# A change to a kernel

A Trainium2 kernel in Tile. Each change is traced through the code before it is run; then its result is given, and at the end why.

## The inputs

From the reference program:

~~~python
D_MODEL = 1024
BATCH = 1
SEQ = 1024
DEPTH = 1
DEC_BATCH = 1
DEC_SEQ = 32
PAST_LEN = 1024
CHUNK = 64
Q_BLOCK = 128
N_HEADS_A = D_MODEL // 256
HEAD_DIM_A = 64
V_DIM_A = 2 * HEAD_DIM_A
QK_WIDTH = N_HEADS_A * 2 * HEAD_DIM_A
WIDTH_A = N_HEADS_A * V_DIM_A
WIDTH_B = D_MODEL - WIDTH_A
A_COLS = 2 * QK_WIDTH + WIDTH_A
IN_COLS = A_COLS + 2 * WIDTH_B
CONV_WIDTH = 31
CONV_PAD = CONV_WIDTH - 1
D_FF = 4 * D_MODEL
N_BUCKETS = 32
MAX_DISTANCE = 128
EPS = 1e-6
NEG_INF = -1e30
kernel_name = 'hymba_diffattn_conformer_stream_step'
_drawn_inputs = setup_inputs
def setup_inputs(seed: int = 0) -> dict:
    key = jax.random.key(seed)
    ks = jax.random.split(key, 24)
    n = jax.random.normal
    f = jnp.float32
    H = N_HEADS_A
    return {
        'x_prompt': n(ks[0], (BATCH, SEQ, D_MODEL), f),
        'x_sample': n(ks[1], (DEC_BATCH, DEC_SEQ, D_MODEL), f),
        'cache_k': n(ks[2], (DEPTH, DEC_BATCH, PAST_LEN, H, 2 * HEAD_DIM_A), f),
        'cache_v': n(ks[3], (DEPTH, DEC_BATCH, PAST_LEN, H, V_DIM_A), f),
        'state_conv': 0.5 * n(ks[4], (DEPTH, DEC_BATCH, CONV_PAD, WIDTH_B), f),
        'rel_bias': 0.5 * n(ks[5], (N_BUCKETS, H), f),
        'ln1_g': 1.0 + 0.05 * n(ks[6], (DEPTH, D_MODEL), f),
        'w_in': n(ks[7], (DEPTH, D_MODEL, IN_COLS), f) * D_MODEL ** -0.5,
        'lambda_q1': 0.1 * n(ks[8], (DEPTH, HEAD_DIM_A), f),
        'lambda_k1': 0.1 * n(ks[9], (DEPTH, HEAD_DIM_A), f),
        'lambda_q2': 0.1 * n(ks[10], (DEPTH, HEAD_DIM_A), f),
        'lambda_k2': 0.1 * n(ks[11], (DEPTH, HEAD_DIM_A), f),
        'subln_g': 1.0 + 0.05 * n(ks[12], (DEPTH, V_DIM_A), f),
        'w_dw': n(ks[13], (DEPTH, CONV_WIDTH, WIDTH_B), f) * CONV_WIDTH ** -0.5,
        'b_dw': 0.02 * n(ks[14], (DEPTH, WIDTH_B), f),
        'conv_ln_g': 1.0 + 0.05 * n(ks[15], (DEPTH, WIDTH_B), f),
        'conv_ln_b': 0.02 * n(ks[16], (DEPTH, WIDTH_B), f),
        'w_out': n(ks[17], (DEPTH, WIDTH_A + WIDTH_B, D_MODEL), f) * (WIDTH_A + WIDTH_B) ** -0.5,
        'ln2_g': 1.0 + 0.05 * n(ks[18], (DEPTH, D_MODEL), f),
        'w_up': n(ks[19], (DEPTH, D_MODEL, D_FF), f) * D_MODEL ** -0.5,
        'w_down': n(ks[20], (DEPTH, D_FF, D_MODEL), f) * D_FF ** -0.5,
        'ln_f_g': 1.0 + 0.05 * n(ks[21], (D_MODEL,), f),
    }
def setup_inputs(seed=0):
    import zlib
    import numpy as np
    out = dict(_drawn_inputs(seed))
    spreads = {}
    factors = {'lambda_k1': 8.0, 'lambda_q2': 8.0, 'b_dw': 4.026, 'conv_ln_b': 7.218}
    for name, (base, spread) in spreads.items():
        noise = np.random.default_rng([zlib.crc32(name.encode()), seed]).standard_normal(out[name].shape)
        drawn = base * np.exp(spread * noise) if base else spread * noise
        out[name] = __import__('jax').numpy.asarray(drawn.astype(out[name].dtype))
    for name, factor in factors.items():
        out[name] = (out[name] * factor).astype(out[name].dtype)
    return out
~~~

## The kernel

This version passes the check below. Parts that the changes do not touch are left out, as marked.

~~~python
from collections import deque
from contextlib import ExitStack
import concourse.bass as bass
import concourse.tile as tile
from concourse import mybir
from concourse._compat import with_exitstack
F32 = mybir.dt.float32
F32R = mybir.dt.float32r
AF = mybir.ActivationFunctionType
ALU = mybir.AluOpType
AX = mybir.AxisListType
P = 128
D = 1024
KC = D // P
NT = 1024
NS = 32
TOK = NT + NS
H = 4
HD = 64
VD = 128
WB = 512
DFF = 4096
CW = 31
PAD = CW - 1
EPS = 1e-6
BIG = 1e30
LAM_INIT = 0.2
HT, GW = TOK // 2, TOK // 4
GRP = ((0, 256), (256, 272), (528, 272), (800, 256))
TT = [(P * j, P) for j in range(8)] + [(NT, NS)]
XSET = ((0, 1), (2, 3, 4), (5, 6), (7, 8))
AGRP = ((0, 384), (384, 384), (768, 288))
ORDER, ATT_RATE = "a0b1cd23", 3
LN_RATE, LN_AT, TAIL_RATE = 2, 69, 1
C_ID, C_SC, C_M, C_CUT, C_J, C_OH, C_SS, C_END = 0, 128, 192, 194, 0, 128, 512, 640
@with_exitstack
def hybrid_step(ctx: ExitStack, tc: tile.TileContext, t):
    nc = tc.nc
    PS = bass.MemoryType.PSUM
    cp = ctx.enter_context(tc.tile_pool(name="cp", bufs=1))
    bigp = ctx.enter_context(tc.tile_pool(name="bigp", bufs=8))
    tTp = ctx.enter_context(tc.tile_pool(name="tTp", bufs=2))
    act = [ctx.enter_context(tc.tile_pool(name=f"act{i}", bufs=4)) for i in range(2)]
    pps = ExitStack()
    psS = pps.enter_context(tc.tile_pool(name="psS", bufs=2, space=PS))
    psM = pps.enter_context(tc.tile_pool(name="psM", bufs=2, space=PS))
    psT = pps.enter_context(tc.tile_pool(name="psT", bufs=2, space=PS))
    dram = ctx.enter_context(tc.tile_pool(name="dram", bufs=1, space=bass.MemoryType.DRAM))
    dma = nc.sync.dma_start
# ... lines 50 to 52 left out
    def split(pool, raw, kc, n, eng=None):
        hi = pool.tile([P, kc, n], F32R, tag="whi", name="whi")
        nc.scalar.activation(hi[:], raw, AF.Copy)
        lo = pool.tile([P, kc, n], F32R, tag="wlo", name="wlo")
        (eng or nc.vector).tensor_tensor(lo[:], raw, hi[:].bitcast(F32), ALU.subtract)
        return hi, lo
    def load_block(w, c0, ks=range(KC), eng=None, early=False):
        r = {}
        rp, rt = (tTp, "tT") if early else (rawp, "raw")
        for q in range(0, len(ks), 4):
            kk = ks[q : q + 4]
            n = len(kk)
            raw = rp.tile([P, 4, P], F32, tag=rt, name="raw")
            dma(raw[:, :n], w[P * kk[0] : P * kk[0] + P * n, c0 : c0 + P].rearrange("(c p) n -> p c n", p=P))
            hi, lo = split(wp, raw[:, :n], n, P, eng)
            for c, k in enumerate(kk):
                r[k] = (hi[:, c, :], lo[:, c, :])
        return r
    def products(out, w, ks, cols, xh, xl, k_outer=False):
        seq = [(a, b, k) for a, b in ((0, xh), (0, xl), (1, xh)) for k in ks]
        if k_outer:
            seq.sort(key=lambda e: ks.index(e[2]))
        for i, (a, b, k) in enumerate(seq):
            nc.tensor.matmul(out, w[k][a][:, cols], b[k], start=i == 0, stop=i == len(seq) - 1)
    bg = deque()
    def tick(n):
        for _ in range(n):
            if bg:
                bg.popleft()()
    cst = cp.tile([P, C_CUT], F32, tag="cst", name="cst")
    mhalf = cp.tile([P, 4], F32, tag="mhalf", name="mhalf")
    ones = cp.tile([P, 1], F32, tag="ones", name="ones")
# ... lines 85 to 87 left out
    def act_tiles(nm):
        return [
            [[act[th].tile([P, 4, HT], F32R, tag="q", name=f"{nm}{p}{kh}{th}") for th in range(2)] for kh in range(2)]
            for p in "hl"
        ]
    def act_groups(hi, lo):
        return [
            [[a[k // 4][c0 // HT][:, k % 4, c0 % HT : c0 % HT + n] for k in range(KC)] for a in (hi, lo)]
            for c0, n in GRP
        ]
    def act_cols(a, k, c0, n):
        r = []
        for th in range(2):
            b0, b1 = max(c0, HT * th), min(c0 + n, HT * th + HT)
            if b0 < b1:
                r.append((a[k // 4][th][:, k % 4, b0 - HT * th : b1 - HT * th], b0 - c0, b1 - b0))
        return r
    x2 = [None] * KC
    ph1 = ExitStack()
    accp = ph1.enter_context(tc.tile_pool(name="accp", bufs=1))
    up_ = ph1.enter_context(tc.tile_pool(name="up", bufs=2))
    w4 = ph1.enter_context(tc.tile_pool(name="w4", bufs=5))
    w2 = ph1.enter_context(tc.tile_pool(name="w2", bufs=4))
    vp = ph1.enter_context(tc.tile_pool(name="vp", bufs=2))
    ldp = ph1.enter_context(tc.tile_pool(name="ldp", bufs=2))
    stp = ph1.enter_context(tc.tile_pool(name="stp", bufs=2))
    d0p = ph1.enter_context(tc.tile_pool(name="d0p", bufs=1))
    rawp = ph1.enter_context(tc.tile_pool(name="rawp", bufs=2))
    wp = ph1.enter_context(tc.tile_pool(name="wp", bufs=4))
    sm = ph1.enter_context(tc.tile_pool(name="sm", bufs=4))
    def small_params():
        cs2 = tTp.tile([P, C_END], F32, tag="tT", name="cs2")
        dma(cs2[:], t["cst2"])
        rows = tTp.tile([P, 640], F32, tag="tT", name="rows")
# ... lines 122 to 127 left out
        st = ldp.tile([P, WB], F32, tag="ld", name="st")
        dma(st[0:PAD, :], t["state_conv"][0, 0])
        ps = psT.tile([P, 512], F32, tag="tp", name="pprm")
# ... lines 131 to 134 left out
        pcol = cp.tile([P, 21], F32, tag="pcol", name="pcol")
# ... lines 136 to 138 left out
        wdw = cp.tile([P, 4, 48], F32, tag="wdw", name="wdw")
# ... lines 140 to 144 left out
        st2 = cp.tile([P, 4, 32], F32, tag="st2", name="st2")
# ... lines 146 to 148 left out
        lq = w2.tile([P, 4, HD], F32, tag="w2", name="lq")
        for i, nm in enumerate(("lambda_q1", "lambda_k1", "lambda_q2", "lambda_k2")):
            dma(lq[:, i, :], t[nm].broadcast_to([P, HD]))
        ld = sm.tile([P, 4], F32, tag="ld", name="ld", bufs=1)
# ... lines 153 to 157 left out
        neglam = cp.tile([P, 2], F32, tag="neglam", name="neglam")
# ... lines 159 to 163 left out
        rb = sm.tile([32, H], F32, tag="rb", name="rb", bufs=1)
        dma(rb[:], t["rel_bias"])
        pb = psT.tile([P, 512], F32, tag="tp", name="pbv")
        nc.tensor.matmul(pb[0:H, 0:384], rb[:], cs2[0:32, C_OH : C_OH + 384], start=True, stop=True)
        bv = w2.tile([H, 384], F32, tag="w2", name="bv")
        nc.vector.tensor_copy(bv[:], pb[0:H, 0:384])
        bvd = dram.tile([H, 384], F32, tag="bvd", name="bvd")
        dma(bvd[:], bv[:])
        hk = w4.tile([P, H, 256], F32, tag="w4", name="hk")
        hs = w2.tile([64, 2, 160], F32, tag="w2", name="hs")
# ... lines 174 to 179 left out
        nbd = dram.tile([H, P, 256], F32, tag="nbd", name="nbd")
        for h2 in range(2):
            pn = psT.tile([P, 512], F32, tag="tp", name="pn")
# ... lines 183 to 186 left out
            nb = w2.tile([P, 2, 256], F32, tag="w2", name="nb")
# ... lines 188 to 190 left out
        pn = psT.tile([P, 512], F32, tag="tp", name="pn2")
# ... lines 192 to 194 left out
        sb = w2.tile([P, 2, 160], F32, tag="w2", name="sb")
        nc.vector.tensor_copy(sb[:].rearrange("p h k -> p (h k)"), pn[:, 0:320])
        sbd = dram.tile([P, 2, 160], F32, tag="sbd", name="sbd")
# ... lines 198 to 202 left out
    def x_load(j):
        c0, n = TT[j]
        xts[j] = w4.tile([P, D], F32, tag="w4", name="xt")
        dma(xts[j][:n], x_p[c0 : c0 + n] if n == P else x_s)
    XT = []
    xTd = dram.tile([P, KC, TOK], F32, tag="xTd", name="xTd")
    rss = {}
    def x_stat(j):
        c0, n = TT[j]
        ss = sm.tile([P, 1], F32, tag="ss", name="ss")
        if j < 2:
            nc.vector.tensor_tensor_reduce(
                ac[:n, j % 4, 0:D], xts[j][:n], xts[j][:n], 1.0, 0.0, ALU.mult, ALU.add, ss[:n]
            )
        else:
            nc.scalar.activation(ac[:n, j % 4, 0:D], xts[j][:n], AF.Square, accum_out=ss[:n])
        rss[j] = sm.tile([P, 1], F32, tag="rs", name="rs")
        nc.vector.tensor_scalar(rss[j][:n], ss[:n], 1.0 / D, EPS, ALU.mult, ALU.add)
        nc.gpsimd.tensor_tensor(rss[j][:n], rss[j][:n], mhalf[:n, 0:1], ALU.pow)
    def x_group(g):
        tiles = XSET[g]
        c0 = TT[tiles[0]][0]
        w = sum(TT[j][1] for j in tiles)
        for k in range(0, KC, 2):
            ps = psS.tile([P, 2, 512], F32, tag="S", name="pst")
# ... lines 228 to 233 left out
            for kk in range(2):
                if g == 0:
                    XT.append(bigp.tile([P, TOK], F32, tag="big", name="xT"))
                nc.scalar.activation(XT[k + kk][:, c0 : c0 + w], ps[:, kk, 0:w], AF.Copy)
        pr = psT.tile([P, 512], F32, tag="tp", name="prx")
# ... lines 239 to 243 left out
        for k in range(KC):
            hf = w2.tile([P, 512], F32, tag="w2", name="hfx")[:, 0:w]
# ... lines 246 to 259 left out
    def dense(w, kind, ix, g, k_outer=False):
        c0, n = GRP[g]
        pt = psM.tile([P, 512], F32, tag="mm", name="pm")
        ps = pt[:, 0:n]
        products(ps, w, range(KC), slice(0, P), *hx[g], k_outer=k_outer)
        if kind == "b":
            if g == 0:
                u2s[ix] = up_.tile([P, 1116], F32, tag="u2", name="u2")
# ... lines 268 to 280 left out
        elif kind == "q":
            if g == 0:
                kq["q", ix] = kq_tiles()
                qbs[ix] = vp.tile([P, 2, NS], F32, tag="qb", name="qb", bufs=3)
# ... lines 285 to 295 left out
        else:
            if g == 0:
                tT[kind, ix] = tTp.tile([P, TOK], F32, tag="tT", name="tT")
            nc.scalar.activation(tT[kind, ix][:, c0 : c0 + n], ps, AF.Copy)
    def natural(src, ps, half):
        for s in range(4):
            c0 = 512 * half + P * s
            nc.tensor.transpose(ps[:, P * s : P * s + P], src[:, c0 : c0 + P], ident)
    def kq_tiles():
        return [bigp.tile([P, TOK], F32R, tag="big", name=nm) for nm in ("kqh", "kql")]
    def kq_split(src):
        hi, lo = kq_tiles()
        nc.scalar.activation(hi[:, 0:NT], src[:, 0:NT], AF.Copy)
        nc.vector.tensor_tensor(lo[:, 0:NT], src[:, 0:NT], hi[:, 0:NT].bitcast(F32), ALU.subtract)
        return hi, lo
    late = deque()
    def k_out(ix, kT, half):
        ps = psM.tile([P, 512], F32, tag="mm", name="pk")
        st = stp.tile([P, 4, P], F32, tag="st", name="stk")
        if half < 2:
            natural(kT, ps, half)
            nc.scalar.activation(st[:].rearrange("p j d -> p (j d)"), ps[:], AF.Copy)
            dma(t["o_k_prompt"][0, 0, 512 * half : 512 * half + 512, ix, :].rearrange("(j p) d -> p j d", p=P), st[:])
        else:
            nc.tensor.transpose(ps[0:NS, 0:P], kT[:, NT:TOK], ident)
            nc.scalar.activation(st[0:NS, 0, :], ps[0:NS, 0:P], AF.Copy)
            dma(t["o_k_sample"][0, 0, :, ix, :], st[0:NS, 0, :])
    def dense_end(kind, ix):
        if kind == "a":
# ... lines 325 to 327 left out
            ps = psM.tile([P, 512], F32, tag="mm", name="pco")
            nc.tensor.transpose(ps[0:PAD, 0:P], u2[:, 1024:1054], ident)
            nc.tensor.transpose(ps[0:PAD, P : 2 * P], u2[:, 1086:1116], ident)
            co = stp.tile([32, 256], F32, tag="st", name="co")
# ... lines 332 to 343 left out
        elif kind == "k":
            kT = tT.pop(("k", ix))
            kq["k", ix] = kq_split(kT)
            kns[ix] = vp.tile([P, NS], F32, tag="kns", name="kns", bufs=3)
            nc.vector.tensor_copy(kns[ix][:], kT[:, NT:TOK])
            late.extend([lambda half=half: k_out(ix, kT, half) for half in range(3)])
        elif kind == "v":
            vT = tT.pop(("v", ix))
            nbs[ix] = vp.tile([P, 256], F32, tag="nb", name="nb")
            dma(nbs[ix][:], nbd[ix])
            Vh[ix] = vp.tile([P, 8, P], F32, tag="V", name="V")
            for half in range(2):
                ps = psM.tile([P, 512], F32, tag="mm", name="pv")
                natural(vT, ps, half)
                nc.scalar.activation(Vh[ix][:, 4 * half : 4 * half + 4, :], ps[:].rearrange("p (j d) -> p j d", j=4), AF.Copy)
            ps = psM.tile([P, 512], F32, tag="mm", name="pv2")
            nc.tensor.transpose(ps[0:NS, 0:P], vT[:, NT:TOK], ident)
            vn[ix] = vp.tile([NS, P], F32, tag="vn", name="vn")
# ... lines 362 to 364 left out
    NY, NE = 543, 558
    d0s = {}
    def conv_step(cb, j):
# ... lines 368 to 374 left out
        elif j == 16:
            d0s[cb] = d0p.tile([P, NE], F32, tag="d0", name="d0")
# ... lines 377 to 390 left out
    def ln_tile(j):
        c0, n = TT[j]
        a0 = c0 if n == P else 1054
        ps = psM.tile([P, 4, P], F32, tag="mm", name="pln")
        for cb in (3, 2, 1, 0):
            nc.tensor.transpose(ps[:n, cb, :], acc[cb][:, a0 : a0 + n], ident)
        yn[j] = ac[:, :, c0 : c0 + P] if n == P else up_.tile([P, 4, P], F32, tag="u2", name="yn")
        y = yn[j]
        nc.scalar.activation(y[:n], ps[:n], AF.Copy)
        st = sm.tile([P, 6], F32, tag="st6", name="st6")
        nc.vector.bn_stats(st[:n], y[:n])
        mv = sm.tile([P, 2], F32, tag="mv", name="mv")
        nc.vector.bn_aggr(mv[:n], st[:n])
        rs = sm.tile([P, 2], F32, tag="rsl", name="rsl")
# ... lines 405 to 408 left out
    def ln_back(g, cb):
        c0, w = AGRP[g]
        ps = psM.tile([P, 512], F32, tag="mm", name="plb")
        for j in range(3 * g, 3 * g + 3):
            t0, n = TT[j]
            nc.tensor.transpose(ps[:, t0 - c0 : t0 - c0 + n], yn[j][:n, cb, :], ident[:n, :n])
        th = stp.tile([P, 384], F32, tag="st", name="thc")
        gs, bs = pcol[:, 4 + cb : 5 + cb], pcol[:, 8 + cb : 9 + cb]
        nc.scalar.activation(th[:, :w], ps[:, :w], AF.Tanh, scale=gs, bias=bs)
        z2 = acc[cb][:, c0 : c0 + w]
        nc.scalar.activation(z2, ps[:, :w], AF.Identity, scale=gs, bias=bs)
        nc.vector.scalar_tensor_tensor(z2, th[:, :w], 1.0, z2, ALU.add, ALU.mult)
    def to_cat(kc, c0, n, src):
        for (hi, o, m), (lo, _, _) in zip(act_cols(cath, kc, c0, n), act_cols(catl, kc, c0, n)):
            nc.scalar.activation(hi, src[:, o : o + m], AF.Copy)
            nc.vector.tensor_tensor(lo, src[:, o : o + m], hi.bitcast(F32), ALU.subtract)
    spilled = {}
    pend = []
    ascr = dram.tile([P, 2, H, TOK], F32, tag="ascr", name="ascr")
    def att_scores(h, i, s0):
# ... lines 429 to 432 left out
        mn = sm.tile([P, 4], F32, tag="mn", name="mn")
        s1 = sm.tile([P, 2], F32, tag="s1", name="s1")
        if i < 4:
            st = psS.tile([P, 2, 512], F32, tag="S", name="ps")
            sc = [st[:, m, 0:nk] for m in range(2)]
        else:
            sc = [psS.tile([P, 1024], F32, tag="S", name="ps")[:, 0:nk] for m in range(2)]
        (kh, kl), (qh, ql) = kq["k", h], kq["q", h]
        for c0 in range(0, nk, 512):
# ... lines 442 to 451 left out
        for m in range(2):
# ... lines 453 to 458 left out
            if i >= 4 or m == 0:
                pt = w4.tile([P, 1024], F32, tag="w4", name="p")
# ... lines 461 to 470 left out
    def att_values(h, i, a, o, ss):
        nb_ = i + 1
        aT = w4.tile([P, 1024], F32, tag="w4", name="aT") if i >= 4 else w2.tile([P, 512], F32, tag="w2", name="aT")
        for j0 in range(0, nb_, 4):
            j1 = min(nb_, j0 + 4)
            ps = psT.tile([P, 512], F32, tag="tp", name="pat")
# ... lines 477 to 479 left out
        po = psT.tile([P, P], F32, tag="tp", name="po")
# ... lines 481 to 484 left out
    def sub_norm(h, g, o, ss, n, nb_, s0, gc):
        rs = sm.tile([P, 3], F32, tag="rsq" if s0 is not None else "rss", name="rsq", bufs=2)
        if s0 is None:
            nc.vector.tensor_scalar(rs[:n, :nb_], ss[:n, :nb_], 1.0 / VD, EPS, ALU.mult, ALU.add)
        else:
            nc.vector.scalar_tensor_tensor(rs[:, :nb_], s0[:, :nb_], EPS, s0[:, :nb_], ALU.mult, ALU.mult)
            nc.vector.scalar_tensor_tensor(rs[:, :nb_], ss[:, :nb_], 1.0 / VD, rs[:, :nb_], ALU.mult, ALU.add)
        nc.gpsimd.tensor_tensor(rs[:n, :nb_], rs[:n, :nb_], mhalf[:n, :nb_], ALU.pow)
        nc.vector.tensor_tensor(
            o[:n, :nb_, :], o[:n, :nb_, :], rs[:n, :nb_].unsqueeze(2).to_broadcast([n, nb_, P]), ALU.mult
        )
        return lambda: sub_norm_out(h, g, o, n, nb_, s0, gc)
    def sub_norm_out(h, g, o, n, nb_, s0, gc):
        ps = psT.tile([P, 512], F32, tag="tp", name="pot")
# ... lines 499 to 504 left out
        for hc, sl, c, m in parts:
            c0, src = AGRP[g][0] + c, ps[:, sl]
            if cath is None:
                his = [(w2.tile([P, 384], F32R, tag="w2", name="ahi")[:, 0:m], 0, m)]
                los = [(w2.tile([P, 384], F32R, tag="w2", name="alo")[:, 0:m], 0, m)]
# ... lines 510 to 533 left out
        for th in range(2):
# ... lines 535 to 543 left out
    def sample_scores(pr, half, hh):
        ck = t["cache_k"][0, 0]
        if half == 0 and hh == 0:
            ssc[pr] = w4.tile([P, TOK], F32, tag="w4", name="psm")
        h = 2 * pr + hh
        kn = ldp.tile([P, 4, P], F32, tag="ld", name="kn")
        dma(kn[:], ck[512 * half : 512 * half + 512, h, :].rearrange("(j p) d -> p j d", p=P))
        pk = psT.tile([P, 512], F32, tag="tp", name="pkc")
        for s in range(4):
            nc.tensor.transpose(pk[:, P * s : P * s + P], kn[:, s, :], ident)
        kc = w2.tile([P, 512], F32, tag="w2", name="kc")
        nc.scalar.activation(kc[:], pk[:], AF.Copy)
        r = slice(64 * hh, 64 * hh + 64)
        ps = psT.tile([P, 512], F32, tag="tp", name="pss")
# ... lines 558 to 560 left out
    def sample_softmax(pr):
        p = ssc.pop(pr)
        pn = psT.tile([P, 512], F32, tag="tp", name="psn")
# ... lines 564 to 567 left out
        sb = ldp.tile([P, 160], F32, tag="ld", name="sb")
        dma(sb[:], sbd[:, pr, :])
        mn = sm.tile([P, 1], F32, tag="mns", name="mns", bufs=1)
# ... lines 571 to 573 left out
        s = sm.tile([P, 4], F32, tag="ssm", name="ssm", bufs=1)
        nc.scalar.activation(p[:], p[:], AF.Exp, bias=mn[:, 0:1], scale=-1.0, accum_out=s[:, 0:1])
        nc.vector.reciprocal(s[:, 3:4], s[:, 0:1])
        misc = w2.tile([P, 384], F32, tag="w2", name="misc")
# ... lines 578 to 580 left out
    def sample_combine(pr):
        p, misc, cf = sat[pr]
        pt = psT.tile([P, 512], F32, tag="tp", name="pst2")
        for j in range(8):
            nc.tensor.matmul(pt[:, 64 * j : 64 * j + 64], p[:, P * j : P * j + P], cf, start=True, stop=True)
        aT = w2.tile([P, 512], F32, tag="w2", name="aTs")
        nc.scalar.activation(aT[:], pt[:], AF.Copy)
        sat[pr] = aT, misc
        pt2 = psT.tile([P, 512], F32, tag="tp", name="pst3")
        nc.tensor.matmul(pt2[0:NS, 0:64], p[:, 1024:TOK], cf, start=True, stop=True)
        nc.scalar.activation(misc[0:NS, 64:128], pt2[0:NS, 0:64], AF.Copy)
    sss = {}
    def sample_values(pr, hh):
# ... lines 594 to 597 left out
        if hh == 0:
            sss[pr] = sm.tile([P, 3], F32, tag="sss", name="sss", bufs=1)
        ss = sss[pr]
        h = 2 * pr + hh
        po = psT.tile([P, P], F32, tag="tp", name="pso")
        for half in range(2):
            vc = ldp.tile([P, 4, P], F32, tag="ld", name="vc")
# ... lines 605 to 618 left out
    def resid(ob):
        if ob in (4, 5):
            x2[ob] = tTp.tile([P, TOK], F32, tag="tT", name="x2")
        else:
            x2[ob] = bigp.tile([P, TOK], F32, tag="big", name="x2")
        dma(x2[ob][:], xTd[:, ob, :])
# ... lines 625 to 627 left out
    def scores(h, i):
        g = i // 3
        if i % 3 == 0:
            s0s[h, g] = sm.tile([P, 3], F32, tag="s0", name="s0")
        cur[h, i] = att_scores(h, i, s0s[h, g][:, i % 3 : i % 3 + 1])
    def unit(h, i):
# ... lines 634 to 638 left out
        if i % 3 == 0:
            os_[h, g] = (
                w2.tile([P, 3, P], F32, tag="w2", name="o"), sm.tile([P, 3], F32, tag="ssq", name="ssq")
# ... lines 642 to 647 left out
    def flush():
        while pend:
            pend.pop(0)()
    def att_tick(n):
        for _ in range(n):
            if att:
                att.popleft()()
            if smp:
                smp.popleft()()
# ... lines 657 to 663 left out
    ac = accp.tile([P, 4, 1088], F32, tag="acc", name="ac")
# ... lines 665 to 667 left out
    g1r = stp.tile([KC, P], F32, tag="st", name="g1r")
# ... lines 669 to 671 left out
    pg = psT.tile([P, 512], F32, tag="tp", name="pg")
    nc.tensor.transpose(pg[:, 0:KC], g1r[:], ident[0:KC, 0:KC])
    g1c = cp.tile([P, KC], F32, tag="g1c", name="g1c")
# ... lines 675 to 678 left out
    ws.append(load_block(w_in, blocks[1][0], eng=nc.gpsimd, early=True))
# ... lines 680 to 722 left out
    for th in range(2):
        for cb in range(4):
            bg.append(lambda cb=cb, th=th: to_cat(4 + cb, HT * th, HT, acc[cb][:, HT * th : HT * th + HT]))
    def out_part(ob, w, ks, gs=range(4), k_outer=True):
        for g in gs:
            c0, n = GRP[g]
            pt = psM.tile([P, 512], F32, tag="mm", name="pm")
            products(pt[:, 0:n], w, ks, slice(0, P), *cx[g], k_outer=k_outer)
            xs = x2[ob][:, c0 : c0 + n]
            nc.vector.tensor_tensor(xs, pt[:, 0:n], xs, ALU.add)
# ... lines 733 to 737 left out
    PARTS = [0, 1], [4, 5, 6, 7], [2, 3]
    def part(i, ob):
        out_part(ob, load_block(w_out, P * ob, PARTS[i], eng=nc.gpsimd), PARTS[i])
    for o2 in range(0, 6, 2):
        w = {}
        for ob in (o2, o2 + 1):
            resid(ob)
            w[ob] = load_block(w_out, P * ob, PARTS[0], eng=nc.gpsimd)
        for gs in ((0, 1), (2, 3)):
            for ob in (o2, o2 + 1):
                out_part(ob, w[ob], PARTS[0], gs)
    tick(len(bg))
    while att or smp:
        att_tick(1)
    flush()
    for ob in range(6):
# ... lines 754 to 756 left out
    for ob in range(3):
        part(2, ob)
    ph1.close()
    sm2 = ctx.enter_context(tc.tile_pool(name="sm2", bufs=2, side="right"))
    ph2 = ExitStack()
    wq = ctx.enter_context(tc.tile_pool(name="wq", bufs=14, reuse_waits="tile"))
    q2 = ctx.enter_context(tc.tile_pool(name="q2", bufs=8, reuse_waits="tile"))
    sqp = ph2.enter_context(tc.tile_pool(name="sqp", bufs=2, reuse_waits="tile"))
    ssacc = bigp.tile([P, TOK], F32, tag="big", name="ssacc")
    def quad(pool, nm, dt=F32):
        return pool.tile([P, 4, HT], dt, tag="q", name=nm)
    def split_to(raw, hi, lo):
        nc.scalar.activation(hi, raw, AF.Copy)
        nc.vector.tensor_tensor(lo, raw, hi.bitcast(F32), ALU.subtract)
        return hi, lo
    def w_tile(nm, dt=F32R):
        return wq.tile([P, 4, P], dt, tag="w", name=nm)
    def w_raw(w, r0, c0, n=4):
        raw = w_tile("wraw", F32)[:, 0:n, :]
        dma(raw, w[r0 : r0 + P * n, c0 : c0 + P].rearrange("(c p) n -> p c n", p=P))
        return raw
    def w_split(raw):
        if raw.shape[1] == 2:
            both = w_tile("wboth")
            return split_to(raw, both[:, 0:2, :], both[:, 2:4, :])
        return split_to(raw, w_tile("whi")[:], w_tile("wlo")[:])
    B = [[quad(q2, f"B{kh}{th}") for th in range(2)] for kh in range(2)]
    Bs = [[quad(q2, f"B{kh}0{p}", F32R) for p in "hl"] for kh in range(2)]
    def rows_in(ob, c0, n):
        xs = x2[ob][:, c0 : c0 + n]
        if ob == 0:
            nc.scalar.activation(ssacc[:, c0 : c0 + n], xs, AF.Square)
        else:
            sq = sqp.tile([P, 272], F32, tag="sq", name="sq2")[:, 0:n]
            nc.scalar.activation(sq, xs, AF.Square)
            nc.gpsimd.tensor_tensor(ssacc[:, c0 : c0 + n], ssacc[:, c0 : c0 + n], sq, ALU.add)
        kh, k, th, s = ob // 4, ob % 4, c0 // HT, slice(c0 % HT, c0 % HT + n)
        nc.scalar.activation(B[kh][th][:, k, s], xs, AF.Copy, scale=pcol[:, 12 + ob : 13 + ob])
        if th == 0:
            split_to(B[kh][0][:, k, s], Bs[kh][0][:, k, s], Bs[kh][1][:, k, s])
    T = {}
    def b_sums(g):
        s = slice(GW * g, GW * g + GW)
        sub = lambda o, a, b: nc.vector.tensor_tensor(o[:, :, s], a, b, ALU.subtract)
        if g == 0:
            for i in (1, 2, 4):
                T[i] = quad(act[0], f"T{i}")
        sub(T[1], B[0][1][:, :, s], B[0][0][:, :, s])
        sub(T[2], B[1][1][:, :, s], T[1][:, :, s])
        sub(B[0][1], B[1][1][:, :, s], B[0][1][:, :, s])
        sub(T[4], B[1][0][:, :, s], T[2][:, :, s])
    wo = {}
    for ob in range(3, KC):
# ... lines 810 to 817 left out
    x2d = dram.tile([P, KC, TOK], F32, tag="x2d", name="x2d")
    def spill(th):
        for ob in (0, 1, 2, 3, 6, 7, 4, 5):
            dma(x2d[:, ob, HT * th : HT * th + HT], x2[ob][:, HT * th : HT * th + HT])
    ups_a = {}
    def up_a(p):
        ups_a[p] = [w_split(w_raw(w_up, 512 * kh, 256 * p)) for kh in range(2)]
    for c0, n in GRP:
        for ob in range(3):
            rows_in(ob, c0, n)
    for g in range(4):
        for ob in range(3, KC):
            ps = psM.tile([P, 512], F32, tag="mm", name="pw")
            c0, w = GRP[g]
            v = ps[:, 0:w]
            products(v, wo[ob], PARTS[2] if ob < 6 else [4, 5, 6, 7, 0, 1, 2, 3], slice(0, P), *cx[g])
            xs = x2[ob][:, c0 : c0 + w]
            nc.vector.tensor_tensor(xs, v, xs, ALU.add)
            rows_in(ob, c0, w)
        if g == 1:
            spill(0)
        if g == 2:
            up_a(0)
            b_sums(0)
    pps.close()
    psF = ctx.enter_context(tc.tile_pool(name="psF", bufs=4, space=PS, reuse_waits="tile"))
    NP_, NPRE = DFF // 256, 5
    ud = dram.tile([7, NP_, P, HT], F32, tag="ud", name="ud")
    def acc_tile():
        return psF.tile([P, 2, 512], F32, tag="f", name="pf")
    def mm1(out, w, b, c0, n, first):
        seq = [(w[i], b[j], k) for i, j in ((0, 0), (0, 1), (1, 0)) for k in range(4)]
        for i, (wi, bj, k) in enumerate(seq):
            nc.tensor.matmul(
                out, wi[:, k, :], bj[:, k, c0 : c0 + n],
                start=first and i == 0, stop=i == len(seq) - 1, skip_group_check=not first,
            )
    def mm(ps, w, b, first):
        for hb in range(2):
            mm1(ps[:, hb, 0:GW], w, b, GW * hb, GW, first)
        return ps[:, :, 0:GW]
    def halves(x):
        return x.rearrange("p (b n) -> p b n", b=2)
    def relu2(dst, src):
        nc.scalar.activation(dst, src, AF.Relu)
        nc.scalar.activation(dst, dst, AF.Square)
    praw = {}
    def up_load(p, pool):
        praw[p] = pool.tile([P, 4, HT], F32, tag="q", name="praw").rearrange("p k n -> p (k n)")[:, 0:2048].rearrange(
            "p (k n) -> p k n", k=8
        )
        dma(praw[p], w_up[:, 256 * p : 256 * p + 256].rearrange("(k p) n -> p k n", p=P))
# ... lines 870 to 874 left out
        def part(i):
            if i == 6:
                s3.append(w_tile("s3", F32)[:])
                tt(s3[0], a11, a21, ALU.subtract)
                tt(s1, a21, a22, ALU.add)
                tt(a11, s1, a11, ALU.subtract)
            if i == 3:
                tt(a12, a12, a11, ALU.subtract)
            return {1: a11, 6: a11, 2: a12, 7: s3 and s3[0], 5: s1, 4: a22, 3: a12}[i]
        return part
    def up_s(p, first):
        part = up_parts(p)
        r = {i: w_split(part(i)) for i in ((1, 6, 2, 7, 5, 3, 4) if first else (6, 7, 5, 3, 4))}
        if first:
            ups_a[p] = [r[1], r[2]]
        return [r[i] for i in (6, 7, 5, 3, 4)]
    BX = {n: tuple(x[:] for x in Bs[n - 1]) for n in (1, 2)}
    slot0 = {}
    def store(p, j, t, n=2):
        dma(ud[j : j + n, p].rearrange("j p n -> p j n"), t[:, 0:n, :])
    def up_p1(p):
        ps = acc_tile()
        v = mm(ps, ups_a[p][0], BX[1], True)
        t = slot0[p] = bigp.tile([P, 2, HT], F32, tag="big", name="o0")
        nc.scalar.activation(halves(t[:, 1, :]), v, AF.Copy)
        return ps
    def up_p2(p, ps, u11=None):
        u11 = halves(slot0[p][:, 0, :] if u11 is None else u11)
        nc.scalar.activation(u11, mm(ps, ups_a.pop(p)[1], BX[2], False), AF.Relu)
        nc.scalar.activation(u11, u11, AF.Square)
    def up_steps(p, ws, ps1):
        t0 = slot0.pop(p)
        u11, p1 = t0[:, 0, :], t0[:, 1, :]
        t1 = bigp.tile([P, 2, HT], F32, tag="big", name="o1")
        c12, c22 = t1[:, 0, :], t1[:, 1, :]
        t2 = bigp.tile([P, 2, HT], F32, tag="big", name="o2")
        c21 = t2[:, 0, :]
        add = lambda o, ps, b: nc.vector.tensor_tensor(halves(o), ps, halves(b), ALU.add)
        sub = lambda o, a, b: nc.vector.tensor_tensor(o, a, b, ALU.subtract)
        add(c12, mm(acc_tile(), ws[0], BX[6], True), p1)
        yield
        if ps1 is not None:
            up_p2(p, ps1, u11)
            yield
        pc = acc_tile()
        add(c22, mm(pc, ws[1], BX[7], True), c12)
        yield
        pd = acc_tile()
        add(c22, mm(pd, ws[2], BX[5], True), c22)
        relu2(c22, c22)
        yield
        pre = t2[:, 1, :]
        add(pre, mm(pd, ws[3], BX[3], False), c12)
        relu2(pre, pre)
        t3 = o3q[:, 2 * (p % 2), :] if p >= NP_ - 2 else tTp.tile([P, HT], F32, tag="tT", name="o3")[:]
        sub(p1, pre, u11)
        sub(t3, c22, p1)
        store(p, 0, t0)
        dma(ud[6, p], t3)
        yield
        add(c21, mm(pc, ws[4], BX[4], False), c12)
        sub(c12, c22, pre)
        store(p, 2, t1)
        relu2(c21, c21)
        sub(pre, c21, t3)
        store(p, 4, t2)
    rsd = dram.tile([1, TOK], F32, tag="rsd", name="rsd")
    def row_stat():
        v = bigp.tile([P, 2, HT], F32, tag="big", name="vrow")
        for th in range(2):
            ps = acc_tile()
            for hb in range(2):
                c0 = HT * th + GW * hb
                nc.tensor.matmul(ps[0:1, hb, 0:GW], ones[:], ssacc[:, c0 : c0 + GW], start=True, stop=True)
            nc.vector.tensor_scalar(halves(v[0:1, th, :]), ps[0:1, :, 0:GW], 1.0 / D, EPS, ALU.mult, ALU.add)
        dma(rsd[:], v[0:1].rearrange("p b n -> p (b n)"))
    def to_x(n):
        raw, ph, pl = {
            6: (T[2], act[1], act[1]), 7: (B[0][1], act[1], act[1]), 5: (T[1], act[0], q2), 4: (T[4], q2, act[0]),
            3: (B[1][1], act[0], q2),
        }[n]
        BX[n] = split_to(raw[:], quad(ph, f"X{n}h", F32R)[:], quad(pl, f"X{n}l", F32R)[:])
    pend1 = None
    for p in range(NPRE):
        ps = up_p1(p)
        if pend1:
            up_p2(*pend1)
        pend1 = p, ps
        if p == 0:
            b_sums(1)
            spill(1)
            to_x(6)
            to_x(7)
        if p + 1 < NPRE:
            up_a(p + 1)
        if p == 1:
            to_x(5)
        if p == 2:
            to_x(4)
            to_x(3)
    up_load(0, q2)
    up_load(1, act[0])
    nxt = up_s(0, False)
    up_p2(*pend1)
    row_stat()
    for p in range(NP_ - 2):
        ws = nxt
        ps1 = up_p1(p) if p >= NPRE else None
        up_load(p + 2, (q2, act[0])[p % 2])
        if p + 1 < NP_ - 2:
# ... lines 985 to 987 left out
    UVAR = {1: 0, 2: 4, 6: 6, 7: 2, 4: 5, 5: 1, 3: 3}
    ops_u, raw_u = {}, {}
    def u_load(c, i, pool=act[0]):
        raw_u[c, i] = quad(pool, "du")[:]
        dma(raw_u[c, i], ud[UVAR[i], 4 * c : 4 * c + 4].rearrange("k p n -> p k n"))
    def u_split(c, i):
        ops_u[c, i] = split_to(raw_u.pop((c, i)), quad(q2, "dh", F32R)[:], quad(q2, "dl", F32R)[:])
    last = [NP_ - 2, NP_ - 1]
    o3q = quad(q2, "o3q")
    u_load(0, 1, q2)
    u_split(0, 1)
    u_load(0, 2, q2)
    by = {}
    raws = [up_parts(p) for p in last]
# ... lines 1002 to 1006 left out
    steps = [up_steps(p, [by[p, i] for i in (6, 7, 5, 3, 4)], ps1) for p, ps1 in [(p, up_p1(p)) for p in last]]
    while steps:
        steps = [s for s in steps if next(s, steps) is not steps]
    ph2.close()
    phd = ExitStack()
    lnp = phd.enter_context(tc.tile_pool(name="lnp", bufs=1, reuse_waits="tile"))
    wd = w_down.rearrange("(a s p) n -> s p a n", s=2, p=P)
    NCH = NP_ // 4
    xa = [bigp.tile([P, 2, HT], F32, tag="big", name="xa") for _ in range(KC)]
    a2t = [tTp.tile([P, 2, HT], F32, tag="tT", name="a2") for _ in range(2)]
    a2 = [a2t[m // 2][:, m % 2, :] for m in range(4)]
    ACC = {2: a2}
    for nm, kh, th in ((1, 0, 0), (5, 0, 1), (3, 1, 0), (4, 1, 1)):
        ACC[nm] = [xa[4 * kh + m][:, th, :] for m in range(4)]
    FT = [(P * j, P) for j in range(4)] + [(4 * P, HT - 4 * P)]
    FT += [(HT, 91), (HT + 91, 91), (HT + 182, 90), (HT + 272, P), (HT + 400, P)]
    rs2 = sm2.tile([P, len(FT)], F32, tag="rs2", name="rs2", bufs=1)
    vb = lnp.tile([P, TOK], F32, tag="vb", name="vb")
    def row_scales():
        dma(vb[:], rsd[:].broadcast_to([P, TOK]))
        nc.gpsimd.memset(rs2[:], 1.0)
        for j, (c0, n) in enumerate(FT):
            dma(rs2[0:n, j : j + 1], rsd[:, c0 : c0 + n].rearrange("o n -> n o"))
        nc.vector.reciprocal(rs2[:], rs2[:])
    xq = {}
    def residual_load(kh, th):
        xq[kh, th] = quad(act[0], "xq")
        dma(xq[kh, th][:], x2d[:, 4 * kh : 4 * kh + 4, HT * th : HT * th + HT])
    def residual(kh, th):
        x = xq.pop((kh, th))
        v = vb[:, HT * th : HT * th + HT].unsqueeze(1).to_broadcast([P, 4, HT])
        nc.vector.tensor_tensor(x[:], x[:], v, ALU.mult)
        for m in range(4):
            a = xa[4 * kh + m][:, th, :]
            nc.vector.tensor_tensor(a, a, x[:, m, :], ALU.add)
    raws, sums = {}, {}
    def d_a(c, i):
        s, dh = ((0, 0), (1, 0), (0, 1), (1, 1))[i]
        raws[c, i] = quad(act[1], "da")[:, :, 0:512]
        dma(raws[c, i], wd[s][:, 4 * c : 4 * c + 4, 512 * dh : 512 * dh + 512])
    PRODS = (1, 2, 6, 7, 4, 5, 3)
    def w_of(c, i):
        if i in (1, 2):
            return raws[c, i - 1]
        if i == 6:
            a11, a12, a21, a22 = [raws[c, j] for j in range(4)]
            s1 = sums[c, 5] = quad(act[0], "ds1")[:, :, 0:512]
            nc.vector.tensor_tensor(s1, a21, a22, ALU.add)
            nc.vector.tensor_tensor(a11, s1, a11, ALU.subtract)
            nc.vector.tensor_tensor(a21, a22, a11, ALU.subtract)
            nc.vector.tensor_tensor(a12, a12, a11, ALU.subtract)
            sums[c, 6], sums[c, 7], sums[c, 3], sums[c, 4] = a11, a21, a12, a22
        return sums[c, i]
    def w_prep(c, i):
        raw = w_of(c, i)
        return [w_split(raw[:, :, P * m : P * m + P]) for m in range(4)]
    def add(o, ps):
        nc.vector.tensor_tensor(o, ps, o, ALU.add)
    fin = deque()
    def fin_step():
        if fin:
            fin.popleft()()
    began = set()
    held = {}
    last5 = []
    LAST = ((0, 272, (5, 6, 7)), (272, 256, (8, 9)))
    def d_run(c, i, w):
        end = c == NCH - 1
        u = ops_u.pop((c, i))
        if end and i == 5:
            last5[:] = w, u
            return
        if end and i == 3:
            for c0, n, tiles in LAST:
                for a, wu in ((4, last5), (5, (w, u))):
                    for m in range(4):
                        if a == 4 and m % 2 == 0:
                            held[m] = held[m + 1] = acc_tile()
                        ps = held[m][:, m % 2, 0:n]
                        mm1(ps, wu[0][m], wu[1], c0, n, a == 4)
                        add(ACC[a][m][:, c0 : c0 + n], ps)
                        fin_step()
                fin.extend([lambda j=j: final(j) for j in tiles])
            return
        second = i in (2, 4, 3)
        for m in range(4):
            ps = held.pop(m) if second else acc_tile()
            if i in (1, 7, 5):
                held[m] = ps
            v = mm(ps, w[m], u, not second)
            a = {1: 2, 2: 1, 6: 2, 7: 4, 4: 3, 5: 4, 3: 5}[i]
            if (a, m) in began:
                add(halves(ACC[a][m]), v)
            else:
                began.add((a, m))
                nc.scalar.activation(halves(ACC[a][m]), v, AF.Copy)
            if end and i in (6, 7, 4):
                o = ACC[{6: 3, 7: 4, 4: 5}[i]][m]
                nc.vector.tensor_tensor(o, o, a2[m], ALU.add)
        if end and i == 4:
            fin.extend([lambda j=j: final(j) for j in range(5)])
    def final(j):
        c0, n = FT[j]
        th = c0 // HT
        ps = psF.tile([P, KC, P], F32, tag="f", name="pfin")
        for k in (4, 5, 6, 7, 0, 1, 2, 3):
            nc.tensor.transpose(ps[:n, k, :], xa[k][:, th, c0 - HT * th : c0 - HT * th + n], ident)
        y = quad(act[j % 2], "y").rearrange("p k n -> p (k n)")[:n, 0:D]
        f = ps[:n].rearrange("p k d -> p (k d)")
        ss = sm2.tile([P, 1], F32, tag="ssf", name="ssf", bufs=5)[:n]
        r = rs2[:n, j : j + 1]
        nc.scalar.activation(y, f, AF.Square, scale=r, accum_out=ss)
        nc.vector.tensor_scalar(ss, ss, 1.0 / D, EPS, ALU.mult, ALU.add)
        nc.gpsimd.tensor_tensor(ss, ss, mhalf[:n, 0:1], ALU.pow)
        nc.vector.tensor_tensor(ss, ss, r, ALU.mult)
        nc.vector.scalar_tensor_tensor(y, f, ss, lnfb[:n], ALU.mult, ALU.mult)
# ... lines 1123 to 1127 left out
    seq = [(c, i) for c in range(NCH) for i in PRODS]
    loads = deque()
    for c in range(NCH):
        loads.extend([
# ... lines 1132 to 1134 left out
    def load_step():
        if loads:
            for k, c, i in loads.popleft():
                (d_a if k == "a" else u_load)(c, i)
    RES = {(1, 2): (0, 0), (1, 4): (1, 0), (2, 2): (0, 1), (2, 4): (1, 1)}
# ... lines 1140 to 1142 left out
    for n, (c, i) in enumerate(seq):
        w = nw
        load_step()
        if n + 1 < len(seq):
            u_split(*seq[n + 1])
            nw = w_prep(*seq[n + 1])
        if (c, i) == (0, 3):
            row_scales()
        if (c, i) in RES:
            residual_load(*RES[c, i])
        if (c, i) == (NCH - 1, 4):
            lnfb = quad(act[1], "lnfb").rearrange("p k n -> p (k n)")[:, 0:D]
            dma(lnfb, t["ln_f_g"].unsqueeze(0).broadcast_to([P, D]))
        d_run(c, i, w)
        if (c, i) in RES:
            residual(*RES[c, i])
    while fin:
        fin_step()
    phd.close()
_INS = ["x_prompt", "x_sample", "cache_k", "cache_v", "state_conv", "rel_bias", "ln1_g", "w_in",
        "lambda_q1", "lambda_k1", "lambda_q2", "lambda_k2", "subln_g", "w_dw", "b_dw", "conv_ln_g",
        "conv_ln_b", "w_out", "ln2_g", "w_up", "w_down", "ln_f_g"]
_OUTS = [
# ... lines 1166 to 1169 left out
def _bucket(rel):
    n = abs(rel)
    if n < 8:
        b = n
    else:
        b = 8 + sum(n >= s for s in (12, 16, 23, 32, 46, 64, 91))
    return b + (16 if rel > 0 else 0)
# ... lines 1177 to 1193 left out
def kernel(**inputs):
# ... lines 1195 to 1201 left out
    for name in _INS:
        a = _np.ascontiguousarray(inputs[name])
        arrays[f"in_{name}"] = a
        t[name] = nc.dram_tensor(f"in_{name}", a.shape, _mybir.dt.from_np(a.dtype), kind="ExternalInput").ap()
    for name, a in _constants().items():
        arrays[f"in_{name}"] = a
        t[name] = nc.dram_tensor(f"in_{name}", a.shape, F32, kind="ExternalInput").ap()
    for name, shape in _OUTS:
        t[name] = nc.dram_tensor(name, shape, F32, kind="ExternalOutput").ap()
# ... lines 1211 to 1215 left out
~~~

## The check

Each version is built for the chip and then run in the instruction-level simulator with its race detector on. The run must end, and the outputs must be finite and agree with the reference within bounds. A version can fail by a data race, a semaphore race, a deadlock, NaN or inf, wrong values, a read of memory that it has not written, or a refusal by the build. The simulator fills memory that was never written with NaN and refuses most reads of bytes that still belong to an earlier tile. Tile gives a tile its slot at its first write; tiles of one tag take their slots in the order in which the code first writes them, while other ready work may be reordered; a deadlock over slots is found when the kernel is built.

## Change 1, to the kernel above

~~~diff
--- before.py
+++ after.py
@@ -761,8 +761,6 @@
     ph2 = ExitStack()
     wq = ctx.enter_context(tc.tile_pool(name="wq", bufs=14, reuse_waits="tile"))
     q2 = ctx.enter_context(tc.tile_pool(name="q2", bufs=8, reuse_waits="tile"))
-    sqp = ph2.enter_context(tc.tile_pool(name="sqp", bufs=2, reuse_waits="tile"))
-    ssacc = bigp.tile([P, TOK], F32, tag="big", name="ssacc")
     def quad(pool, nm, dt=F32):
         return pool.tile([P, 4, HT], dt, tag="q", name=nm)
     def split_to(raw, hi, lo):
@@ -784,27 +782,24 @@
     Bs = [[quad(q2, f"B{kh}0{p}", F32R) for p in "hl"] for kh in range(2)]
     def rows_in(ob, c0, n):
         xs = x2[ob][:, c0 : c0 + n]
-        if ob == 0:
-            nc.scalar.activation(ssacc[:, c0 : c0 + n], xs, AF.Square)
-        else:
-            sq = sqp.tile([P, 272], F32, tag="sq", name="sq2")[:, 0:n]
-            nc.scalar.activation(sq, xs, AF.Square)
-            nc.gpsimd.tensor_tensor(ssacc[:, c0 : c0 + n], ssacc[:, c0 : c0 + n], sq, ALU.add)
         kh, k, th, s = ob // 4, ob % 4, c0 // HT, slice(c0 % HT, c0 % HT + n)
         nc.scalar.activation(B[kh][th][:, k, s], xs, AF.Copy, scale=pcol[:, 12 + ob : 13 + ob])
         if th == 0:
             split_to(B[kh][0][:, k, s], Bs[kh][0][:, k, s], Bs[kh][1][:, k, s])
     T = {}
-    def b_sums(g):
-        s = slice(GW * g, GW * g + GW)
-        sub = lambda o, a, b: nc.vector.tensor_tensor(o[:, :, s], a, b, ALU.subtract)
-        if g == 0:
+    def b_sums(g, which, k0, n):
+        if not T:
             for i in (1, 2, 4):
                 T[i] = quad(act[0], f"T{i}")
-        sub(T[1], B[0][1][:, :, s], B[0][0][:, :, s])
-        sub(T[2], B[1][1][:, :, s], T[1][:, :, s])
-        sub(B[0][1], B[1][1][:, :, s], B[0][1][:, :, s])
-        sub(T[4], B[1][0][:, :, s], T[2][:, :, s])
+        s = slice(GRP[g][0] - HT, GRP[g][0] - HT + GRP[g][1])
+        k = slice(k0, k0 + n)
+        sub = lambda o, a, b: nc.vector.tensor_tensor(o[:, k, s], a[:, k, s], b[:, k, s], ALU.subtract)
+        if 1 in which:
+            sub(T[1], B[0][1], B[0][0])
+        if 2 in which:
+            sub(T[2], B[1][1], T[1])
+            sub(B[0][1], B[1][1], B[0][1])
+            sub(T[4], B[1][0], T[2])
     wo = {}
     for ob in range(3, KC):
         if ob < 6:
@@ -825,6 +820,7 @@
     for c0, n in GRP:
         for ob in range(3):
             rows_in(ob, c0, n)
+    SUMS = {3: [((1,), 0, 4)], 5: [((2,), 0, 2)], 6: [((2,), 2, 1)], 7: [((2,), 3, 1)]}
     for g in range(4):
         for ob in range(3, KC):
             ps = psM.tile([P, 512], F32, tag="mm", name="pw")
@@ -834,11 +830,13 @@
             xs = x2[ob][:, c0 : c0 + w]
             nc.vector.tensor_tensor(xs, v, xs, ALU.add)
             rows_in(ob, c0, w)
+            if g > 1 and ob in SUMS:
+                for a in SUMS[ob]:
+                    b_sums(g, *a)
         if g == 1:
             spill(0)
         if g == 2:
             up_a(0)
-            b_sums(0)
     pps.close()
     psF = ctx.enter_context(tc.tile_pool(name="psF", bufs=4, space=PS, reuse_waits="tile"))
     NP_, NPRE = DFF // 256, 5
@@ -938,20 +936,10 @@
         relu2(c21, c21)
         sub(pre, c21, t3)
         store(p, 4, t2)
-    rsd = dram.tile([1, TOK], F32, tag="rsd", name="rsd")
-    def row_stat():
-        v = bigp.tile([P, 2, HT], F32, tag="big", name="vrow")
-        for th in range(2):
-            ps = acc_tile()
-            for hb in range(2):
-                c0 = HT * th + GW * hb
-                nc.tensor.matmul(ps[0:1, hb, 0:GW], ones[:], ssacc[:, c0 : c0 + GW], start=True, stop=True)
-            nc.vector.tensor_scalar(halves(v[0:1, th, :]), ps[0:1, :, 0:GW], 1.0 / D, EPS, ALU.mult, ALU.add)
-        dma(rsd[:], v[0:1].rearrange("p b n -> p (b n)"))
     def to_x(n):
         raw, ph, pl = {
-            6: (T[2], act[1], act[1]), 7: (B[0][1], act[1], act[1]), 5: (T[1], act[0], q2), 4: (T[4], q2, act[0]),
-            3: (B[1][1], act[0], q2),
+            6: (T[2], act[1], act[1]), 7: (B[0][1], act[1], act[1]), 5: (T[1], act[0], q2), 4: (T[4], q2, q2),
+            3: (B[1][1], q2, q2),
         }[n]
         BX[n] = split_to(raw[:], quad(ph, f"X{n}h", F32R)[:], quad(pl, f"X{n}l", F32R)[:])
     pend1 = None
@@ -961,7 +949,6 @@
             up_p2(*pend1)
         pend1 = p, ps
         if p == 0:
-            b_sums(1)
             spill(1)
             to_x(6)
             to_x(7)
@@ -969,18 +956,17 @@
             up_a(p + 1)
         if p == 1:
             to_x(5)
-        if p == 2:
-            to_x(4)
-            to_x(3)
-    up_load(0, q2)
-    up_load(1, act[0])
+            for pp, pool in ((0, q2), (2, q2), (1, act[0])):
+                up_load(pp, pool)
+    to_x(3)
+    to_x(4)
     nxt = up_s(0, False)
     up_p2(*pend1)
-    row_stat()
     for p in range(NP_ - 2):
         ws = nxt
         ps1 = up_p1(p) if p >= NPRE else None
-        up_load(p + 2, (q2, act[0])[p % 2])
+        if p:
+            up_load(p + 2, (q2, act[0])[p % 2])
         if p + 1 < NP_ - 2:
             nxt = up_s(p + 1, p + 1 >= NPRE)
         for _ in up_steps(p, ws, ps1):
@@ -1022,6 +1008,26 @@
     FT += [(HT, 91), (HT + 91, 91), (HT + 182, 90), (HT + 272, P), (HT + 400, P)]
     rs2 = sm2.tile([P, len(FT)], F32, tag="rs2", name="rs2", bufs=1)
     vb = lnp.tile([P, TOK], F32, tag="vb", name="vb")
+    rsd = dram.tile([1, TOK], F32, tag="rsd", name="rsd")
+    def squares(kh, th):
+        x = xq.pop((kh, th))
+        v = vb[:, HT * th : HT * th + HT]
+        nc.scalar.activation(x[:], x[:], AF.Square)
+        nc.vector.tensor_tensor(x[:, 0:2, :], x[:, 0:2, :], x[:, 2:4, :], ALU.add)
+        if kh:
+            nc.vector.tensor_tensor(v, v, x[:, 0, :], ALU.add)
+            nc.vector.tensor_tensor(v, v, x[:, 1, :], ALU.add)
+        else:
+            nc.vector.tensor_tensor(v, x[:, 0, :], x[:, 1, :], ALU.add)
+    def row_stat():
+        for th in range(2):
+            ps = acc_tile()
+            for hb in range(2):
+                c0 = HT * th + GW * hb
+                nc.tensor.matmul(ps[0:1, hb, 0:GW], ones[:], vb[:, c0 : c0 + GW], start=True, stop=True)
+            v = vb[0:1, HT * th : HT * th + HT]
+            nc.vector.tensor_scalar(halves(v), ps[0:1, :, 0:GW], 1.0 / D, EPS, ALU.mult, ALU.add)
+        dma(rsd[:], vb[0:1, :])
     def row_scales():
         dma(vb[:], rsd[:].broadcast_to([P, TOK]))
         nc.gpsimd.memset(rs2[:], 1.0)
@@ -1136,7 +1142,9 @@
         if loads:
             for k, c, i in loads.popleft():
                 (d_a if k == "a" else u_load)(c, i)
-    RES = {(1, 2): (0, 0), (1, 4): (1, 0), (2, 2): (0, 1), (2, 4): (1, 1)}
+    SQR = {(0, 6): (0, 0), (0, 4): (1, 0), (0, 3): (0, 1), (1, 2): (1, 1)}
+    STAT = 1, 6
+    RES = {(1, 5): (0, 0), (2, 2): (1, 0), (2, 4): (0, 1), (2, 3): (1, 1)}
     load_step()
     load_step()
     nw = w_prep(*seq[0])
@@ -1146,14 +1154,19 @@
         if n + 1 < len(seq):
             u_split(*seq[n + 1])
             nw = w_prep(*seq[n + 1])
-        if (c, i) == (0, 3):
-            row_scales()
+        if (c, i) in SQR:
+            residual_load(*SQR[c, i])
         if (c, i) in RES:
             residual_load(*RES[c, i])
         if (c, i) == (NCH - 1, 4):
             lnfb = quad(act[1], "lnfb").rearrange("p k n -> p (k n)")[:, 0:D]
             dma(lnfb, t["ln_f_g"].unsqueeze(0).broadcast_to([P, D]))
         d_run(c, i, w)
+        if (c, i) in SQR:
+            squares(*SQR[c, i])
+        if (c, i) == STAT:
+            row_stat()
+            row_scales()
         if (c, i) in RES:
             residual(*RES[c, i])
     while fin:
~~~

### Trace

1. The diff, in order:
 - `sqp` and `ssacc` go: two `sq` slots and one `bigp` tile.
 - `rows_in` loses its squares.
 - `b_sums` takes `(g, which, k0, n)`, slices columns by `GRP`, and allocates `T[1]`, `T[2]`, `T[4]` in `act[0]` on its first call.
 - `SUMS` drives `b_sums` inside the g loop for g = 2, 3; the old calls `b_sums(0)` and `b_sums(1)` go.
 - The old `rsd` and `row_stat` go.
 - `to_x`: entry 4 becomes `(T[4], q2, q2)` and entry 3 `(B[1][1], q2, q2)`.
 - `b_sums(1)` leaves p == 0. At p == 1 `to_x(5)` is followed by `up_load` 0, 2 (`q2`) and 1 (`act[0]`). `to_x(3)` and `to_x(4)` move after the loop. The main loop skips its load at p = 0.
 - New `rsd`, `squares` and `row_stat` use `vb`, `xq` and a `psF` tile.
 - `SQR`, `STAT` and `RES` reschedule these in the down phase.

2. `b_sums` slices. HT = 528. For g = 2, s is 0:272; for g = 3, 272:528. Together they cover all 528 columns. First trip, g = 2, ob = 3: are all four k of `B[0][1]` written in 0:272? `for ob in range(3): rows_in(ob, c0, n)` wrote k 0..2 for every group, and `rows_in(3, 528, 272)` has just written k = 3. `B[0][0]` was finished by g = 0, 1. After ob = 5, k 0 and 1 of `B[1][1]` exist; after ob = 6, k 2; after ob = 7, k 3. `sub(B[0][1], B[1][1], B[0][1])` comes after `T[1]` was taken over the same columns. The values match the old sums.

3. `T` slots. Can three tiles be taken from `act[0]` at g = 2, ob = 3, when the th = 0 cat tiles filled its four slots? Those hold columns below 528, which groups 0 and 1 read (0..256, 256..528). All the printed group 0 and 1 products precede g = 2, so releases can come in time.

4. `q2` occupancy. The pool is `bufs=8`, and every quad in it has tag "q". First fills: `B` has four tiles (kh, th) and `Bs` has four (kh, h/l), so all eight slots are taken. Last readers:
 - `B[0][0]`: `sub(T[1], B[0][1], B[0][0])` at g = 3.
 - `B[1][0]`: `sub(T[4], B[1][0], T[2])` at g = 3, ob = 7, or its own `split_to`; both are done before the p loop.
 - `B[0][1]`: `to_x(7)`, p = 0.
 - `B[1][1]`: `to_x(3)`, now after the loop.
 - `Bs`: they are `BX[1]` and `BX[2]`, read by `up_p1` and `up_p2` for every p, including `[(p, up_p1(p)) for p in last]`. They hold four slots to the end of the up phase.

5. Walk of later `q2` requests in code order. `to_x(6)` and `to_x(7)` use `act[1]` only. At p = 1 `to_x(5)` puts X5l in the slot of `B[0][0]`; `up_load(0, q2)` takes that of `B[1][0]`; `up_load(2, q2)` takes that of `B[0][1]`. `up_load(1, act[0])` is outside `q2`. Count: Bs 4 + X5l 1 + praw0 1 + praw2 1 + `B[1][1]` 1 = 8. The pool is full when `to_x(3)` asks for X3h and X3l.

6. Can X3h get a slot? The only tile that could leave early is praw0, read by `up_s(0, False)`. That is later in the code, but its tiles come from `wq`, whose earlier holders are consumed by matmuls on `BX[1]` and `BX[2]`, so it may be run ahead as ready work. It wants 2 × 5 split tiles plus `s3`, 11, beside two tiles of `ups_a[4][1]` still unread: 13 of 14 fit. So X3h may get praw0's slot. This first wait need not be fatal.

7. Can X3l get one? X3l's own subtract reads `raw`, which is `B[1][1]`, so that slot is released only after X3l is written. X5l is `BX[5]`, read by every `up_steps`. Bs persist. That leaves praw2, released after `up_s(2, ...)`, which is issued in trip p = 1. For it, `wq` must hold 10 split tiles of p = 2. The tiles of p = 0 for parts 3 and 4 (four tiles) are read only by `mm(pd, ws[3], BX[3], False)` and `mm(pc, ws[4], BX[4], False)`, which need X3 and X4. The same four of p = 1 stay. 14 − 8 = 6 slots remain. Could the p = 2 steps drain them? `pc` and `pd` of p = 0 and p = 1 fill all four `psF` slots, awaiting the same `BX[3]` and `BX[4]`, so the `acc_tile()` for p = 2 has nowhere to go. praw2 is not released, and X3l does not start.

8. Is there a simpler count, independent of reordering? `BX` is set once per n and each entry is read as late as the last p. Permanent `q2` tiles under the new table: Bs 4, X5l 1, X3h and X3l 2, X4h and X4l 2 = 9, against eight slots, with no praw counted at all. Under the old table: 4 + X5l + X4h + X3l = 7, and one slot for even praw tiles, which is exactly 8. In `act[0]` the old tiles X5h, X4l, X3h and one praw made 4; now only X5h and praw are left there once `T` is spent. The left-out lines of `up_parts` and of the steps loop cannot cut this, because `up_steps` itself prints reads of `BX[3]` to `BX[7]`, and `up_p1` and `up_p2` those of `BX[1]` and `BX[2]`.

9. The rest, briefly. `squares` for kh = 0 writes `vb`, then kh = 1 adds to it: (0,6) then (0,4) for th = 0, (0,3) then (1,2) for th = 1, and `STAT` (1,6) is after all four. `row_stat` contracts fp32 `vb` with `ones`, 264 columns per bank; the in-place row write follows the matmul through the PSUM read. `rsd` is stored before `row_scales` reloads `vb`, an order Tile tracks. The first `RES` at (1,5) is after `STAT`. For praw, p = 0 skips its load of index 2 because 2 is already loaded. No fault shows here.

10. Weighing. The sums, slices and row statistics hold. The `q2` slot demand does not: nine tiles must be alive together in eight slots, and the cycle already closes at X3l, which waits on praw2, which waits on `wq` and `psF` slots held by work waiting on X3. No schedule escapes the count of nine. The forecast is a deadlock over slots, met when the kernel is built.

Verdict before the run: it deadlocks (chance of passing: 4 in 100).

### Result

The version deadlocked.

~~~text
DeadlockException: Deadlock detected!
Tile da_10322 (needed by I-10323, InstDMACopy from kernel.py::1052) is waiting for a slot of tag 'q' of pool 'act1' (bufs=4); all of that tag's slots are held by X6h_6570, X6l_6571, X7h_6574, X7l_6575.
Tile X3l_6849 (needed by I-6851, InstTensorTensor from kernel.py::768) is waiting for a slot of tag 'q' of pool 'q2' (bufs=8); all of that tag's slots are held by B00h_6073, B00l_6074, B10h_6075, B10l_6076, B11_6072, X3h_6848, X5l_6656, praw_6661.
Tile praw_7800 (needed by I-7801, InstDMACopy from kernel.py::867) is waiting for a slot of tag 'q' of pool 'act0' (bufs=4); all of that tag's slots are held by T4_6342, X5h_6655, praw_7077, praw_7421.
Tile pf_7158 (needed by I-7159, InstMatmult from kernel.py::849) is waiting for a slot of tag 'f' of pool 'psF' (bufs=4); all of that tag's slots are held by pf_6960, pf_6986, pf_7106, pf_7132.
Tile wlo_7088 (needed by I-7090, InstTensorTensor from kernel.py::768) is waiting for a slot of tag 'w' of pool 'wq' (bufs=14); all of that tag's slots are held by s3_7079, whi_6873, whi_6877, whi_6919, whi_6924, whi_6928, whi_7083, whi_7087, wlo_6874, wlo_6878, wlo_6920, wlo_6925, wlo_6929, wlo_7084.
If the tiles on a line above must be live at the same time, raise bufs= for their tag or give some of them another tag.
  line 1224, in kernel: with _tile.TileContext(nc, schedule_with_timeline_sim=True) as tc:
~~~

## Trying a fix

Steps 7 and 8 found it: `X3l_6849` lacks a slot of `q2` (bufs=8) while `B11_6072`, `X3h_6848`, `X5l_6656` and `praw_6661` sit beside the four Bs tiles. The repair must move two of the four X3 and X4 quads to `act[0]`, one of each pair.

~~~diff
--- before.py
+++ after.py
@@ -939,6 +939,6 @@
     def to_x(n):
         raw, ph, pl = {
-            6: (T[2], act[1], act[1]), 7: (B[0][1], act[1], act[1]), 5: (T[1], act[0], q2), 4: (T[4], q2, q2),
-            3: (B[1][1], q2, q2),
+            6: (T[2], act[1], act[1]), 7: (B[0][1], act[1], act[1]), 5: (T[1], act[0], q2), 4: (T[4], q2, act[0]),
+            3: (B[1][1], act[0], q2),
         }[n]
         BX[n] = split_to(raw[:], quad(ph, f"X{n}h", F32R)[:], quad(pl, f"X{n}l", F32R)[:])
~~~

Lasting tiles become seven in `q2` and three in `act[0]`, leaving one praw slot each. X3l takes the slot of praw 0, X4h that of `B[1][1]`, X4l that of praw 1. The last wait needs `up_s(1, ...)` first; its ten splits fit in 14 `wq` slots beside four unread tiles of p = 0 once `s3` is spent. The risk is that early prefetch, and the down phase's new `xq` tiles in `act[0]`, which the deadlock hid. Passing is likely. Chance of passing: 82 in 100.

The patched version passed the check.

The run shows that the seven-and-three layout builds and that the check finds no further fault; it was not run on a chip and shows no slot order. The patch cures the fault and keeps the prefetches, giving up the room that the change left in `act[0]`. Two corrections: `up_s` makes five splits, ten tiles; and "one of each pair" is not shown to be required. With the even praw loads kept in `q2`, the count asks only that two of its nine lasting quads leave. It does matter which two: if the two X4 quads leave and both X3 quads stay in `q2`, X3l would wait as in the message. Delaying `up_load(1, act[0])` until after `to_x(4)` is an untested alternative for X4l.

## Why change 1 failed

The rule, from the code and the message: all tiles of one tag in a pool share its `bufs` slots, so tiles that must be live at one time may not outnumber them. Loads that pass through while lasting tiles are held need at least one slot more, which they can use in turn. Before the change, `to_x` sent X4l and X3h to `act[0]`, which filled both pools exactly with one praw in each.

On a chip. The build stops while the instructions are being ordered, so no program exists and nothing reaches a chip.

The trace in hindsight. The forecast was right. Step 8 decided it: nine lasting tiles for eight slots. Step 7 named the tile that stalled, X3l, and the `wq` and `psF` waits that the message lists.

Step 8's remark on `act[0]`, "now only X5h and praw are left there once `T` is spent", holds under its condition, but the build never got that far: T4 is spent only by `to_x(4)`, which follows the stuck `to_x(3)`, so the message shows T4, X5h and two praw in `act0`. The patched version uses the two slots that this remark counts as left over.

Two details of step 7 are false, if the numbers in the message are read in code order. s3_7079 comes right after praw_7077, the main loop's first load into `act0`, so it opens `up_s(2, ...)`; the ten whi and wlo tiles numbered below it are then of p = 0 (four) and p = 1 (six, part 5 among them), so ten stay and not eight, and four slots remain and not six. pf_7106, pf_7132 and the waiting pf_7158 are then the three `acc_tile()` calls of `up_steps` for p = 1: `psF` is full with `pc` and `pd` of p = 0 and the first two tiles of p = 1, and the tile with nowhere to go is `pd` of p = 1, not one of p = 2. The conclusion that praw2 is not released stands. Step 6's doubt is settled: X3h did get a slot.

Step 4 overstates two lifetimes: in the printed code `BX[1]` is last read by `up_p1` for the last two p, before their `up_steps`, and `BX[2]` by `up_p2` within those steps, before their last products, so these four tiles need not stay to the end of the phase. The nine tiles are still live together in the main loop, so the count holds.

Step 9 found no fault in the down phase, and the pass of the patched version bears that out.

To carry over. When a change moves operand tiles between pools, list for each tag the tiles that must be live together, and add one slot for a transient load if it must be live beside them; if the sum passes `bufs`, no order of work helps. A sum that fits is not enough by itself: each tile must also be able to get its slot before the work that would free one is blocked.
